# A change to a kernel

A Trainium2 kernel in Tile. Each change is traced through the code before it is run; then its result is given, and at the end why.

## The inputs

From the reference program:

~~~python
D_MODEL = 1024
BATCH = 1
SEQ = 1024
DEPTH = 2
N_MIXERS = 2
N_ATTN_LAYERS = (DEPTH + N_MIXERS - 1) // N_MIXERS
N_GMLP_LAYERS = DEPTH // N_MIXERS
HEAD_DIM = 64
N_HEADS = D_MODEL // HEAD_DIM
N_KV_HEADS = N_HEADS // 4
KV_GROUP = N_HEADS // N_KV_HEADS
Q_WIDTH = N_HEADS * HEAD_DIM
KV_WIDTH = N_KV_HEADS * HEAD_DIM
QKV_WIDTH = Q_WIDTH + 2 * KV_WIDTH
Q_BLOCK = 128
ROPE_THETA = 10000.0
ROPE_PAIRS_AXIS = HEAD_DIM // 4
GRID_W = 64
GMLP_FFN = 6 * D_MODEL
GMLP_HALF = GMLP_FFN // 2
GMLP_CHUNK = 128
GMLP_GROUPS = 16
GMLP_GROUP_WIDTH = GMLP_HALF // GMLP_GROUPS
MLP_HIDDEN = 4 * D_MODEL
N_MOD = 6
EPS = 1e-6
kernel_name = "hybrid_gqa_gmlp_adaln_encoder"
_drawn_inputs = setup_inputs
def setup_inputs(seed: int = 0) -> dict:
    key = jax.random.key(seed)
    ks = jax.random.split(key, 20)
    def nrm(k, shape, scale):
        return jax.random.normal(k, shape, jnp.float32) * scale
    return {
        "x": nrm(ks[0], (BATCH, SEQ, D_MODEL), 1.0),
        "c": nrm(ks[1], (BATCH, D_MODEL), 1.0),
        "ada_w": nrm(ks[2], (DEPTH, D_MODEL, N_MOD * D_MODEL), 0.5 * D_MODEL ** -0.5),
        "ada_b": nrm(ks[3], (DEPTH, N_MOD * D_MODEL), 0.01),
        "norm1_g": 1.0 + nrm(ks[4], (DEPTH, D_MODEL), 0.05),
        "norm2_g": 1.0 + nrm(ks[5], (DEPTH, D_MODEL), 0.05),
        "attn_w_qkv": nrm(ks[6], (N_ATTN_LAYERS, D_MODEL, QKV_WIDTH), D_MODEL ** -0.5),
        "attn_q_norm_g": 1.0 + nrm(ks[7], (N_ATTN_LAYERS, HEAD_DIM), 0.05),
        "attn_k_norm_g": 1.0 + nrm(ks[8], (N_ATTN_LAYERS, HEAD_DIM), 0.05),
        "attn_w_o": nrm(ks[9], (N_ATTN_LAYERS, Q_WIDTH, D_MODEL), Q_WIDTH ** -0.5),
        "gmlp_w_in": nrm(ks[10], (N_GMLP_LAYERS, D_MODEL, GMLP_FFN), D_MODEL ** -0.5),
        "gmlp_b_in": nrm(ks[11], (N_GMLP_LAYERS, GMLP_FFN), 0.01),
        "gmlp_ln_g": 1.0 + nrm(ks[12], (N_GMLP_LAYERS, GMLP_HALF), 0.05),
        "gmlp_ln_b": nrm(ks[13], (N_GMLP_LAYERS, GMLP_HALF), 0.01),
        "gmlp_w_s": nrm(ks[14], (N_GMLP_LAYERS, GMLP_GROUPS, GMLP_CHUNK, GMLP_CHUNK), GMLP_CHUNK ** -0.5),
        "gmlp_b_s": 1.0 + nrm(ks[15], (N_GMLP_LAYERS, GMLP_GROUPS, GMLP_CHUNK), 0.05),
        "gmlp_w_out": nrm(ks[16], (N_GMLP_LAYERS, GMLP_HALF, D_MODEL), GMLP_HALF ** -0.5),
        "mlp_w_in": nrm(ks[17], (DEPTH, D_MODEL, MLP_HIDDEN), D_MODEL ** -0.5),
        "mlp_w_out": nrm(ks[18], (DEPTH, MLP_HIDDEN, D_MODEL), MLP_HIDDEN ** -0.5),
    }
def setup_inputs(seed=0):
    import zlib
    import numpy as np
    out = dict(_drawn_inputs(seed))
    spreads = {}
    factors = {'norm1_g': 3.169,
     'attn_q_norm_g': 8.0,
     'attn_k_norm_g': 8.0,
     'gmlp_b_in': 8.0,
     'gmlp_ln_g': 5.684,
     'gmlp_ln_b': 48.039,
     'gmlp_b_s': 5.513}
    for name, (base, spread) in spreads.items():
        noise = np.random.default_rng([zlib.crc32(name.encode()), seed]).standard_normal(out[name].shape)
        drawn = base * np.exp(spread * noise) if base else spread * noise
        out[name] = __import__('jax').numpy.asarray(drawn.astype(out[name].dtype))
    for name, factor in factors.items():
        out[name] = (out[name] * factor).astype(out[name].dtype)
    return out
~~~

## The kernel

This version passes the check below. Parts that the changes do not touch are left out, as marked.

~~~python
import math
from contextlib import ExitStack
import numpy as np
import concourse.bass as bass
import concourse.tile as tile
from concourse import mybir
from concourse._compat import with_exitstack
from concourse.masks import make_identity
F32 = mybir.dt.float32
F32R = mybir.dt.float32r
AF = mybir.ActivationFunctionType
ALU = mybir.AluOpType
AX = mybir.AxisListType
PSUM = bass.MemoryType.PSUM
P = 128
D = 1024
KT = 8
SEQ = 1024
HALF = 512
NH = 16
NKV = 4
HD = 64
EPS = 1e-6
CB = 512
INS = (
    "xT", "cond", "cols", "ada", "adan", "wqkv", "qkg", "wo", "wu", "wv", "bv", "ws", "wsn", "bs", "wgo", "wi",
    "wm", "rope", "sel",
)
@with_exitstack
def encoder_kernel(ctx: ExitStack, tc: tile.TileContext, t: dict, out: bass.AP):
    nc = tc.nc
    V, S, G, T = nc.vector, nc.scalar, nc.gpsimd, nc.tensor
    const = ctx.enter_context(tc.tile_pool(name="const", bufs=1))
    small = ctx.enter_context(tc.tile_pool(name="small", bufs=3))
    mem = ctx.enter_context(tc.tile_pool(name="mem", bufs=1))
    uid = [0]
    def nm(s):
        uid[0] += 1
        return f"{s}_{uid[0]}"
    def pin(ins):
        tc.keep_in_program_order(ins)
    pinned = [False]
    def hold(ins):
        if pinned[0]:
# ... lines 45 to 50 stand in the diff
    def cut(n):
        if part:
            part["es"].close()
        es = ExitStack()
        part.update(es=es, n=n, pool=es.enter_context(tc.tile_pool(name=nm("part"), bufs=1)))
    def cwide(dt=F32, shape=(1024,)):
        return part["pool"].tile([P] + list(shape), dt, tag="c", name=nm("c"), bufs=4)
    def cslot(dt=F32):
        return part["pool"].tile([P, 512], dt, tag="c", name=nm("c"), bufs=8)
    def wide(tag, dt=F32, shape=(1024,)):
        if tag == "c":
            return cwide(dt, shape)
        return mem.tile([P] + list(shape), dt, tag=tag, name=nm(tag), bufs=SLOTS[tag])
    def f32(ap):
        return ap.bitcast(F32)
    ident = const.tile([P, P], F32, name="ident")
    make_identity(nc, ident)
    identr = const.tile([P, P], F32R, name="identr")
    V.tensor_copy(identr, ident)
    ones = const.tile([P, P], F32, name="ones")
    V.memset(ones, 1.0)
    epst = const.tile([P, 1], F32, name="epst")
    V.memset(epst, EPS)
    mhalf = const.tile([P, 1], F32, name="mhalf")
    V.memset(mhalf, -0.5)
    kw = (KT, P)
    plan = [(("wo", m), kw) for m in (*range(KT), *range(WA))]
    issued = []
    def issue_w():
        key, shape = plan[len(issued)]
        raw = wide("w", F32, shape)
        src = t[key[0]]
# ... lines 83 to 85 left out
        hi = wide("s", F32R, shape)
        lo = wide("s", F32R, shape)
        S.copy(hi, raw)
        G.tensor_tensor(lo, raw, f32(hi), ALU.subtract)
# ... lines 90 to 96 left out
        k, hi, lo = issued[i]
# ... lines 98 to 106 left out
    amod = const.tile([P, 2, 2, KT], F32, name="amod")
    ngb = const.tile([P, KT], F32, name="ngb")
    cond = []
    def mod_raw(layer, j, k, tag):
        raw = wide(tag)
        return raw, nc.sync.dma_start(raw, t["ada"][layer, j * KT + k])
    def mod_load(layer, j, k, tag="w", late=True, raw=None):
# ... lines 114 to 118 left out
        ins = V.scalar_tensor_tensor(raw, raw, 1.0, cond[0], ALU.mult, ALU.mult, accum_out=acc)
        b = adab[:, layer, j, k : k + 1]
        hold(ins)
# ... lines 122 to 124 left out
        elif j == 0:
            hold(S.activation(acc, acc, AF.Identity, bias=b))
        else:
            hold(V.scalar_tensor_tensor(amod[:, layer, 0, k : k + 1], acc, ng[:, layer, 0, k : k + 1],
                                        ngb[:, k : k + 1], ALU.mult, ALU.add))
    def mod_scale(layer, which, k):
        V.scalar_tensor_tensor(amod[:, layer, which, k : k + 1], mod[:, layer, 3 * which + 1, k : k + 1],
                               1.0, ng[:, layer, which, k : k + 1], ALU.add, ALU.mult)
    pending = [(0, j, k) for j in (2, 4, 3) for k in range(KT)]
    late = [(0, 5, k) for k in range(KT)] + [(1, j, k) for j in (2, 3, 5) for k in range(KT)]
    class Slabs:
# ... lines 136 to 139 left out
        def ahead(self, n):
            while self.load and len(self.raw) < n:
                g, dt = self.load.pop(0)
                self.raw[(g, dt)] = wide("w")
                nc.sync.dma_start(self.raw[(g, dt)], t["adan"][g[0], g[1], dt])
        def step(self, bank, go):
# ... lines 146 to 153 left out
            if dt == 0:
                self.acc[g] = wide("s")
                pin(G.tensor_scalar(self.acc[g], raw, condc[:, 0:1], None, ALU.mult))
            else:
                pin(G.tensor_scalar(raw, raw, condc[:, dt : dt + 1], None, ALU.mult))
                pin(G.tensor_tensor(self.acc[g], self.acc[g], raw, ALU.add))
            if dt == KT - 1:
                self.ends.append((self.n + 3, g))
        def end(self, g, bank):
# ... lines 163 to 168 left out
            if j in (1, 4):
                which = j // 3
                V.scalar_tensor_tensor(amod[:, layer, which], mod[:, layer, j], 1.0, ng[:, layer, which],
                                       ALU.add, ALU.mult)
    slabs = Slabs([(1, 1), (1, 0), (1, 4)])
    def mod_ahead():
        layer, j, k = pending.pop(0)
        raw = wide("w")
        pin(nc.sync.dma_start(raw, t["ada"][layer, j * KT + k]))
        def rest():
            acc = mod[:, layer, j, k : k + 1]
            pin(V.scalar_tensor_tensor(raw, raw, 1.0, cond[0], ALU.mult, ALU.mult, accum_out=acc))
# ... lines 181 to 190 left out
    def rsqrt_small(ms, n):
        r = small.tile([P, n], F32, tag="r", name=nm("r"))
        if n <= 8:
            G.tensor_tensor(r, ms, mhalf.broadcast_to([P, n]), ALU.pow)
            return r
        y = small.tile([P, n], F32, tag="y", name=nm("y"), bufs=2)
        S.activation(y, ms, AF.Sqrt)
        hold(V.reciprocal(y, y))
        e = small.tile([P, n], F32, tag="e", name=nm("e"), bufs=2)
        hold(V.scalar_tensor_tensor(e, y, -0.5, y, ALU.mult, ALU.mult))
        hold(V.tensor_tensor(e, e, ms, ALU.mult))
        hold(V.scalar_tensor_tensor(r, e, 1.5, y, ALU.add, ALU.mult))
        return r
    class SquareSum:
        def __init__(self):
            self.acc = None
        def add(self, xk, eng=V):
            sq = slot()
            hold(S.activation(sq, xk, AF.Square))
            if self.acc is None:
                self.acc = sq
            else:
                hold(eng.tensor_tensor(self.acc, self.acc, sq, ALU.add))
            return sq
    def norm_rstd(sqs, bank):
        return norm_rb(norm_ss(sqs, bank), bank)
    def norm_ss(sqs, bank):
        acc = sqs.acc
        ps = bank("ss")[:, :4]
        for j in range(4):
            hold(T.matmul(ps[:, j : j + 1], acc[:, j * P : (j + 1) * P], ones[:, 0:1], start=True, stop=True))
        return norm_r(ps)
    def norm_st(sqs, bank):
        ps = bank("ss")
        for j in range(4):
            hold(T.transpose(ps[:, j * P : (j + 1) * P], sqs.acc[:, j * P : (j + 1) * P], ident))
        ss = small.tile([P, 4], F32, tag="ss", name=nm("ss"), bufs=1)
        hold(V.tensor_reduce(ss, ps.rearrange("p (j f) -> p j f", j=4), AX.X, ALU.add))
        return norm_r(ss)
    def norm_r(ps):
        ms = small.tile([P, 4], F32, tag="ms", name=nm("ms"))
        hold(V.tensor_scalar(ms, ps, 1.0 / D, EPS, ALU.mult, ALU.add))
        r = rsqrt_small(ms, 4)
        return r
    def norm_rb(r, bank, keep=False):
        ps = bank("rb")
        for j in range(4):
            hold(T.transpose(ps[:, j * P : (j + 1) * P], r[:, j : j + 1].broadcast_to([P, P]), ident))
        if keep:
            return ps
        rb = slot()
# ... lines 242 to 250 stand in the diff
        return hi
    def norm_lo(u, hi, layer, which, k):
        lo = slot(F32R)
        hold(V.scalar_tensor_tensor(lo, u, mod[:, layer, 3 * which, k : k + 1], f32(hi), ALU.add, ALU.subtract))
        return hi, lo
    def norm_hl(u, layer, which, k):
        return norm_lo(u, norm_hi(u, layer, which, k), layer, which, k)
    def norm_apply(xt, layer, which, rb):
        us, hs = [], []
        for k in range(KT + 1):
            if k < KT:
                us.append(norm_u(xt[k], layer, which, k, rb))
# ... lines 263 to 270 stand in the diff
    def norm_h(xk, layer, which, k, rb, eng):
        u = slot()
        eng.tensor_tensor(u, xk, rb, ALU.mult)
        S.activation(u, u, AF.Identity, scale=amod[:, layer, which, k : k + 1],
                     bias=mod[:, layer, 3 * which, k : k + 1])
        return u
    def forms_a(xt, layer, which, rb):
        f = {"raw": {}}
        def step(k):
            if k < KT:
                f["raw"][k] = norm_h(xt[k], layer, which, k, rb, G if k in NA else V)
            if k:
                f[("1" if k < 5 else "2", (k - 1) % 4)] = split(f["raw"][k - 1])
        f["todo"] = [lambda k=k: step(k) for k in range(KT + 1)]
        return f
    def more(f, n=1, left=0):
        while f["todo"] and (n > 0 or (left is not None and len(f["todo"]) > left)):
            f["todo"].pop(0)()
            n -= 1
    def forms_b(f, xt, layer, which, rb, order, apart=False):
        raw = f.pop("raw")
        src = {q: [None] * 4 for q in "345678"}
        src["4"] = [raw[kt + 4] for kt in range(4)]
        b12, b22, t3 = src["5"], src["3"], src["7"]
        def h(kt):
            b12[kt] = norm_h(xt[kt], layer, which, kt, rb, V)
            b22[kt] = norm_h(xt[kt + 4], layer, which, kt + 4, rb, V)
        def forms(kt):
            if kt == 0:
                h(0)
            if kt < 3:
                h(kt + 1)
            b11, b21 = raw.pop(kt), raw.pop(kt + 4)
# ... lines 304 to 310 stand in the diff
                subtract("54")
        def subtract(qs):
            for q in qs:
                while left[q]:
                    a, b = left[q].pop(0)
# ... lines 316 to 322 stand in the diff
                subtract(q)
            later(q)
        left = {"5": [], "4": []}
        return [lambda kt=kt: forms(kt) for kt in range(4)] + [lambda q=q: last(q) for q in order]
    def winograd(wsrc, npair, f, sink, first=0, hook=None, begin=None):
        kept = min(first, 2)
        loads = [2 * p for p in range(kept)] + [2 * p + 1 for p in range(kept)]
        loads += list(range(2 * kept, 2 * npair))
        raws = {}
        passing = {}
        def load():
            if loads:
                m = loads.pop(0)
                raws[m] = wide("w")
                nc.sync.dma_start(raws[m], wsrc(m))
        def load_passing(q, p):
            if kept <= p < first and q in "12":
                passing[(q, p)] = slot()
                i = 4 * int(q) - 4
                nc.sync.dma_start(passing[(q, p)], wsrc(2 * p)[:, i : i + 4])
        units = [(q, p) for q in "12" for p in range(first)]
        early = len(units)
        for p in range(npair):
            units += [(q, p) for q in ("65473" if p < first else "1265473")]
        sf = {}
        def half(p, q):
            i = int(q[1]) - 1
            return raws[2 * p + int(q[0]) - 1][:, i * 512 : (i + 1) * 512]
        def prep(i):
            q, p = units[i]
            if i + TA < early:
                load_passing(*units[i + TA])
            if (q, p) in passing:
                sf[(q, p)] = split(passing.pop((q, p)))
                return
            w_ = wide("s", F32R)
            hi, lo = w_[:, :512], w_[:, 512:]
# ... lines 360 to 424 left out
                more(f, 0, 4 if i == 0 else 0)
            run(*units[i])
            if hook:
                hook(i)
    cut(4)
    def load_x(hf, k):
        x_ = xslot()
        nc.sync.dma_start(x_, t["xT"][k * P : (k + 1) * P, hf * HALF : (hf + 1) * HALF])
        return x_
    p_x = ctx.enter_context(tc.tile_pool(name="p_x", bufs=4, space=PSUM))
    def bank_x(s, shape=(P, 512), dt=F32):
        return p_x.tile(list(shape), dt, tag="mm", name=nm(s))
    def bank_y(s, shape=(P, 512), dt=F32):
        return p_y.tile(list(shape), dt, tag="mm", name=nm(s))
    rowsum = const.tile([P, 8, NH], F32, name="rowsum")
    es_a = ctx.enter_context(ExitStack())
    ps_s = es_a.enter_context(tc.tile_pool(name="ps_s", bufs=2, space=PSUM))
    def bank_s(s, shape=(P, 512), dt=F32):
        return ps_s.tile([P, SEQ], dt, tag="s", name=nm(s))[: shape[0], : shape[1]]
    qn = {}
    kst = {}
    vt = {}
    deferred = {}
    if True:
        wq = {}
        def qkv_w(cb, kp, eng, keep=False):
            raw = qkv_hi(cb, kp, keep)
            for i in range(2):
                qkv_lo(cb, kp, raw, i, eng)
        def qkv_hi(cb, kp, keep):
            raw = wide("c", F32, (2, CB))
# ... lines 456 to 462 stand in the diff
                hold(S.copy(hi, raw[:, i]))
                wq[(cb, 2 * kp + i)] = (hi, lo)
            return raw
        def qkv_lo(cb, kp, raw, i, eng):
            hi, lo = wq[(cb, 2 * kp + i)]
            hold(eng.tensor_tensor(lo, raw[:, i], f32(hi), ALU.subtract))
        def qkv_w2(kp):
            lo = wide("c", F32R, (2, CB))
            for i in range(2):
                raw, hi = xslot(), slot(F32R)
                nc.sync.dma_start(raw, t["wqkv"][2, kp][:, i])
                hold(S.copy(hi, raw))
                hold(V.tensor_tensor(lo[:, i], raw, f32(hi), ALU.subtract))
                wq[(2, 2 * kp + i)] = (hi, lo[:, i])
        def qkv_mm(cb, kp, ps, hp, part=(0, 1)):
            for i in part:
                k = 2 * kp + i
                wh, wl = wq[(cb, k)]
                for j in range(4):
                    hh = hp[k][0][:, j * P : (j + 1) * P]
                    hl = hp[k][1][:, j * P : (j + 1) * P]
                    hold(T.matmul(ps[j], hh, wh, start=k == 0, stop=False))
                    hold(T.matmul(ps[j], hh, wl, start=False, stop=False))
                    hold(T.matmul(ps[j], hl, wh, start=False, stop=k == KT - 1))
        def banks(y):
            if not y:
                return [bank_x("qkv") for _ in range(4)]
            r = []
            for _ in range(2):
                b = ps_s.tile([P, SEQ], F32, tag="s", name=nm("qkv"))
                r += [b[:, :512], b[:, 512:]]
            return r
        def k_copies(ps):
            raws = []
            for jj in range(2):
                raw = slot()
                for i in range(2):
# ... lines 500 to 509 stand in the diff
        def values(hf, ps):
            for j in range(4):
                v_ = slot(F32R)
                vv = v_.rearrange("p (g s d) -> p g s d", g=NKV, s=2)
                pv = ps[j][:, 256:].rearrange("p (g d) -> p g d", g=NKV)
                S.copy(vv[:, :, 0], pv)
                pin(V.tensor_tensor(vv[:, :, 1], pv, f32(vv[:, :, 0]), ALU.subtract))
                vt[hf * 4 + j] = v_
        def heads(ap, nt=1):
            return ap.rearrange("p (t h d) -> p t h d", t=nt, d=HD)
        def qk_sums(src):
            ss = small.tile([P, len(src), 8], F32, tag="qss", name=nm("qss"))
            for j in range(len(src)):
                sq = slot()
# ... lines 524 to 546 stand in the diff
        def q_rope(hf, cb, src, r, js, add=None):
            for j in js:
                d = qk_rope(src[j], 0, hf * 4 + j, 1, V, add)
# ... lines 550 to 556 stand in the diff
                qk_scale(kd[j], r, j)
        def q_stage(qq, g):
            qh = []
            for j in range(2):
                q_ = qn[(2 * qq + j, g // 2)]
                src = q_[:, (g % 2) * 256 : (g % 2) * 256 + 256].rearrange("p (h d) -> p h d", h=4)
                d_ = slot(F32R)
                dv = d_.rearrange("p (h s d) -> p h s d", h=4, s=2)
                G.tensor_copy(dv[:, :, 0], src)
                G.tensor_tensor(dv[:, :, 1], src, f32(dv[:, :, 0]), ALU.subtract)
                qh.append(d_)
            return qh
        def kstacks(hf, kd, bank):
            for gp in range(2):
                pt = bank("kt")
                for j in range(4):
                    src = kd[j // 2][:, (j % 2) * 256 + gp * P : (j % 2) * 256 + (gp + 1) * P]
                    T.transpose(pt[:, j * P : (j + 1) * P], src, ident)
                for i in range(2):
                    a, b = 64 * i, 64 - 64 * i
                    hi, lo = xslot(F32R), xslot(F32R)
                    S.copy(hi[a : a + 64], pt[a : a + 64])
                    V.tensor_tensor(lo[a : a + 64], pt[a : a + 64], f32(hi[a : a + 64]), ALU.subtract)
                    S.copy(hi[b : b + 64], f32(hi[a : a + 64]))
                    S.copy(lo[b : b + 64], f32(lo[a : a + 64]))
                    kst[(2 * gp + i, hf, 0)], kst[(2 * gp + i, hf, 1)] = hi, lo
        row = wide("c")
        nc.sync.dma_start(row[0:1, :], t["cond"])
        S.activation(row[0:1, :], row[0:1, :], AF.Silu)
        xs = [load_x(0, k) for k in range(KT)]
        cond[:] = [wide("s")]
        def stay(n, src):
            dm = bank_s("dm")
            for _ in range(n):
                hold(T.matmul(dm[:, :P], ones, src[:, :P], start=True, stop=True))
# ... lines 592 to 594 left out
        for i in range(2):
            cps.append(bank_x("cb"))
            hold(T.matmul(cps[i], ones[0:1, :], row[0:1, i * 512 : (i + 1) * 512], start=True, stop=True))
# ... lines 598 to 603 left out
        for i in range(2):
            hold(S.copy(cond[0][:, i * 512 : (i + 1) * 512], cps[i]))
        hold(S.activation(condc, condc, AF.Silu))
        hold(V.scalar_tensor_tensor(ngb, adab[:, 0, 1], 1.0, ng[:, 0, 0], ALU.add, ALU.mult))
# ... lines 608 to 616 left out
        rb = slot()
        hs = []
        def first_h(k):
# ... lines 620 to 623 left out
            u = norm_u(xs[k], 0, 0, k, rb if k else rbp)
            hi = norm_hi(u, 0, 0, k)
            if k == 0:
                hold(S.copy(rb, rbp))
# ... lines 628 to 647 left out
        def tables_load():
            cs = [slot(), slot()]
# ... lines 650 to 652 left out
            for i in range(2):
                for s in range(2):
                    nc.sync.dma_start(gb[:, (2 * i + s) * HD : (2 * i + s + 1) * HD],
                                      t["qkg"][i, s : s + 1].broadcast_to([P, HD]))
            return cs, gb
        def tables(cs, gb):
            for i in range(2):
                row = []
                for s in range(2):
                    r_ = slot()
                    g_ = gb[:, (2 * i + s) * HD : (2 * i + s + 1) * HD]
                    hold(V.scalar_tensor_tensor(
                        r_.rearrange("p (a d) -> p a d", d=HD),
                        cs[s].rearrange("p (a d) -> p a d", d=HD),
                        0.125 if i == 0 else 1.0,
                        g_.unsqueeze(1).broadcast_to([P, 8, HD]), ALU.mult, ALU.mult))
# ... lines 669 to 688 left out
        ps = banks(True)
        qkv_mm(2, 0, ps, hs)
        r1 = q_copies(pq, xslot)
# ... lines 692 to 707 left out
        rr = q_sums(r1)
# ... lines 709 to 711 left out
        r2 = q_copies(ps)
# ... lines 713 to 728 left out
        rr2 = q_sums(r2)
        qkv_mm(1, 3, pq, hs1)
        r3 = q_copies(pq)
        q_rope(0, 2, r2, rr2, (0, 1))
        ps = banks(False)
        qkv_mm(2, 0, ps, hs1)
        rr = q_sums(r3)
        q_rope(0, 2, r2, rr2, (2, 3))
        r1 = r3
        qkv_mm(2, 1, ps, hs1)
    x = [[None] * KT, [None] * KT]
    on = {}
    sel = []
    ot = {}
    rT = {}
    def load_sel():
        for i in range(2):
            raw = slot(F32, (32, 512))
            nc.sync.dma_start(raw, t["sel"][:, i * 512 : (i + 1) * 512])
            sel.append(raw)
    def copy_sel():
        for i in range(2):
            s_ = slot(F32R, (32, 512))
            pin(S.copy(s_, sel[i]))
            sel[i] = s_
    def wo_sums(hf):
        ri = small.tile([P, 4, NH], F32, tag="ri", name=nm("ri"), bufs=1)
        V.reciprocal(ri, rowsum[:, 4 * hf : 4 * hf + 4])
        rs = small.tile([P, 4, 2, NH], F32R, tag="rs", name=nm("rs"), bufs=1)
        V.tensor_copy(rs[:, :, 0], ri)
        V.tensor_tensor(rs[:, :, 1], ri, f32(rs[:, :, 0]), ALU.subtract)
        pt = bank_x("rt", (32, 512), F32R)
        for j in range(4):
            T.transpose(pt[:, j * P : (j + 1) * P], rs[:, j].rearrange("p s h -> p (s h)"), identr)
        rT[hf] = slot(F32R, (32, 512))
        S.copy(rT[hf], f32(pt))
    def wo_prep(hf, dt):
        pb = bank_x("bc")
# ... lines 767 to 773 stand in the diff
    def wo_mm(m, halves, bank):
        wh, wl = load_w("wo", m)
        ps = {hf: bank("wo") for hf in halves}
        for hf in halves:
            for k in range(KT):
                hi, lo = on[(k, hf)]
                T.matmul(ps[hf], wh[:, k], hi, start=k == 0, stop=False)
                T.matmul(ps[hf], wh[:, k], lo, start=False, stop=False)
                T.matmul(ps[hf], wl[:, k], hi, start=False, stop=k == KT - 1)
        for hf in halves:
            V.scalar_tensor_tensor(x[hf][m], ps[hf], mod[:, 0, 2, m : m + 1], x[hf][m], ALU.mult, ALU.add)
            (sqA, sqB)[hf].add(x[hf][m])
    sqA, sqB = SquareSum(), SquareSum()
    with ExitStack() as es:
        def q_trans(qh, hp, qst, bank=bank_x):
            pt = bank("qt", dt=F32R)
            for h in range(2):
                for j in range(2):
                    pin(T.transpose(pt[:, (2 * h + j) * P : (2 * h + j + 1) * P],
                                    qh[j][:, (2 * hp + h) * P : (2 * hp + h + 1) * P], identr))
            d_ = slot(F32R)
            pin(S.copy(d_, f32(pt)))
            qst.append(d_)
        class Unit:
            pass
        def s_stage(u, j):
            ps = ps_s.tile([P, SEQ], F32, tag="s", name=nm("s"))
            lhs = u.qst[u.h4 // 2][:, ((u.h4 % 2) * 2 + j) * P : ((u.h4 % 2) * 2 + j + 1) * P]
            for sh in range(2):
                for s in range(2):
                    pin(T.matmul(ps[:, sh * 512 : (sh + 1) * 512], lhs, kst[(u.g, sh, s)],
# ... lines 805 to 807 left out
            u.s.append((ps, mx))
        def e_stage(u, j):
            ps, mx = u.s[j]
            p_ = wide("c")
            pin(S.activation(p_, ps, AF.Exp, bias=mx,
                             accum_out=rowsum[:, 2 * u.qq + j, u.head : u.head + 1]))
            u.p.append(p_)
        def t_stage(u, sp):
            pt = bank_x("t")
            for s in range(2):
                for j in range(2):
                    pin(T.transpose(pt[:, (2 * s + j) * P : (2 * s + j + 1) * P],
                                    u.p[j][:, (2 * sp + s) * P : (2 * sp + s + 1) * P], ident))
            hi = slot(F32R)
            pin(S.copy(hi, pt))
            u.t.append((pt, hi))
        def h_stage(u, sp):
            pt, hi = u.t[sp]
            lo = slot(F32R)
            pin(V.tensor_tensor(lo, pt, f32(hi), ALU.subtract))
            u.pt.append((hi, lo))
        def v_stage(u, sp):
            if sp == 0:
                u.po = bank_x("o", (P, 256))
            hi, lo = u.pt[sp]
            for s in range(2):
                st = 2 * sp + s
                for part, src in ((0, hi), (1, lo)):
                    pin(T.matmul(u.po, vt[st][:, u.g * P : (u.g + 1) * P], src[:, s * 256 : (s + 1) * 256],
                                 start=st == 0 and part == 0, stop=st == 7 and part == 1))
            if sp < 3:
# ... lines 839 to 845 stand in the diff
            pin(S.copy(dst, u.po[b : b + 64]))
            src = slot()[a : a + 64, :256]
            pin(S.copy(src, u.po[a : a + 64]))
            u.fin = (dst, src)
        def f_stage(u, _):
            dst, src = u.fin
            pin(G.tensor_tensor(dst, src, dst, ALU.add))
        stages = dict(s=s_stage, e=e_stage, t=t_stage, h=h_stage, v=v_stage, f=f_stage)
        units = []
        for qq in range(4):
            for g in range(NKV):
                for h4 in range(4):
                    u = Unit()
                    u.qq, u.g, u.h4, u.head = qq, g, h4, 4 * g + h4
                    u.s, u.p, u.t, u.pt = [], [], [], []
                    units.append(u)
        nu = len(units)
        late_mods = []
        nxt = []
        q_trans(qh, 0, nxt, bank_s)
        q_trans(qh, 1, nxt, bank_s)
        qkv_mm(2, 2, ps, hs1)
        units[0].qst = nxt
        s_stage(units[0], 0)
        e_stage(units[0], 0)
        qkv_mm(2, 3, ps, hs1, (0,))
        s_stage(units[0], 1)
        e_stage(units[0], 1)
        qkv_mm(2, 3, ps, hs1, (1,))
        r2 = q_copies(ps)
# ... lines 876 to 882 stand in the diff
            qn[(4 + j, 1)] = d
        def late_rope1(j):
            d = qk_rope(r1[j], 0, 4 + j, 1, G)
            qk_scale(d, rr1, j)
            qn[(4 + j, 0)] = d
        for j in range(4):
            deferred[10 + j] = lambda j=j: late_rope1(j)
            deferred[2 + 2 * j] = lambda j=j: late_sums(j)
            deferred[3 + 2 * j] = lambda j=j: late_rope(j)
        del hs, hs1, xs, xs1, rb, rb1, ps, pk, pq, rk, kd, sq0, sq1, wq, r3
        for i in range(nu + 2):
            u0 = units[i] if i < nu else None
            u1 = units[i - 1] if 0 < i <= nu else None
            u2 = units[i - 2] if i > 1 else None
            if u0:
                if i % 4 == 0:
                    qst, nxt = nxt, []
                u0.qst = qst
            for op in ORDER.split():
                f, w, j = op[0], int(op[1]), int(op[2])
                if f == "m":
                    if i in deferred:
                        deferred.pop(i)()
                    elif i == WO_AT - 6:
                        load_sel()
                    elif WO_AT <= i < WO_AT + 10:
                        if i == WO_AT:
                            copy_sel()
                        elif i == WO_AT + 1:
                            wo_sums(0)
                        else:
# ... lines 914 to 938 left out
    class Out:
# ... lines 940 to 963 left out
                for kt in range(4):
                    at(i + kt - FS - FA, self.load_f, self.units[i][:2] + (kt,))
            for i in range(0, self.n, 4):
                for kt in range(4):
                    at(i + kt - FS, self.split_f, self.units[i][:2] + (kt,))
            for i in range(self.n):
                at(i - LO, self.prep, i)
            for i, (b, q, p) in enumerate(self.units):
                if q in "67" and b < last:
                    at(i - LO + KD, self.store_kept, b, "5" if q == "6" else "3", p)
            self.todo = sorted(todo, key=lambda e: e[:2])
        def ahead(self, i):
            while self.todo and self.todo[0][0] <= i:
                _, _, fn, args = self.todo.pop(0)
                fn(*args)
        def load_w(self, b, c, p):
            a = slot()
            nc.sync.dma_start(a, self.wsrc[b, int(c[0]) - 1, int(c[1]) - 1, p // 2][:, p % 2])
            self.w[(b, c, p)] = a
        def load_w2(self, b, c, s):
            a = wide("wc"[b == self.nblk - 1], F32, (2, 512))
            nc.sync.dma_start(a, self.wsrc[b, int(c[0]) - 1, int(c[1]) - 1, s])
            for i in range(2):
                self.w[(b, c, 2 * s + i)] = a[:, i]
        def load_kept(self, *k):
            self.w[k] = slot()
            nc.sync.dma_start(self.w[k], self.kept[k])
        def store_kept(self, *k):
            nc.sync.dma_start(self.kept[k], self.w.pop(k))
        def load_f(self, k):
            b, q, kt = k
# ... lines 995 to 1001 stand in the diff
            e = G if b else V
            if q == "6":
                e.tensor_tensor(a21, a21, a22, ALU.add)
                self.w[(b, "5", p)] = self.w.pop((b, "21", p))
                e.tensor_tensor(a11, a21, a11, ALU.subtract)
            elif q == "7":
                e.tensor_tensor(a12, a12, a11, ALU.subtract)
                self.w[(b, "3", p)] = self.w.pop((b, "12", p))
                e.tensor_tensor(a11, a22, a11, ALU.subtract)
                del self.w[(b, "11", p)]
            elif q == "4":
                del self.w[(b, "22", p)]
            src = self.w.pop((b, q, p)) if q in "53" else {"1": a11, "2": a12, "6": a11, "4": a22, "7": a11}[q]
            w_ = wide("s", F32R)
            hi, lo = w_[:, :512], w_[:, 512:]
            self.sf[i] = hi, lo
            S.copy(hi, src)
            V.tensor_tensor(lo, src, f32(hi), ALU.subtract)
        def run(self, hook=None, done=None):
            for i in range(self.n):
                self.ahead(i)
                b, q, p = self.units[i]
                hi, lo = self.sf.pop(i)
                last = self.nblk - 1
                begin, end = q in "12" or q in "53" and b == last, q not in "53" or b == last - 1
                key = ("1" if q in "674" else q, p)
                if begin:
                    self.ps[key] = (bank_y if q in "23" else bank_x)("out")
                ps = self.ps[key] if not end or q in "167" else self.ps.pop(key)
                for kt in range(4):
                    th, tl = self.f[(b, q, kt)]
# ... lines 1033 to 1050 left out
        def add(self, hf, j, p, v):
            m = 2 * p + j
            V.scalar_tensor_tensor(x[hf][m], v, self.gate[:, m : m + 1], x[hf][m], ALU.mult, ALU.add)
        def take(self, i, b, q, p, ps, done):
# ... lines 1055 to 1066 left out
            if q == "1":
                if b:
                    add(0, 0, ps)
                else:
                    acc[(q, p)] = slot()
# ... lines 1072 to 1076 left out
            elif b == 0:
                acc[(q, p)] = slot()
# ... lines 1079 to 1086 left out
    def spread(tiles, dst, spare, eng):
        b11, b12, b21, b22 = (tiles[a] for a in ((0, 0), (0, 1), (1, 0), (1, 1)))
        t3 = spare()
        eng.tensor_tensor(t3, b22, b12, ALU.subtract)
        eng.tensor_tensor(b12, b12, b11, ALU.subtract)
        eng.tensor_tensor(b11, b22, b12, ALU.subtract)
        eng.tensor_tensor(b21, b21, b11, ALU.subtract)
        return [lambda: nc.sync.dma_start(dst["7"], t3), lambda: nc.sync.dma_start(dst["5"], b12),
                lambda: nc.sync.dma_start(dst["6"], b11), lambda: nc.sync.dma_start(dst["4"], b21)]
# ... lines 1096 to 1098 left out
        return [{q: dram.tile([P, 512], F32, name=nm("hf")) for q in OUT_FORMS} for _ in range(n)]
    xd = [[dram.tile([P, 512], F32, name=nm("xd")) for _ in range(KT)] for _ in range(2)]
    def spill(hf, ks=range(KT)):
# ... lines 1102 to 1108 left out
    class Halves:
# ... lines 1110 to 1125 left out
        def step(self):
# ... lines 1127 to 1133 left out
            for h in range(2):
                pin(V.scalar_tensor_tensor(raw[h], raw[h], 1.0, self.cond[h], ALU.mult, ALU.mult,
# ... lines 1136 to 1139 left out
    def mlp(layer, fs, sqs, done, hook):
# ... lines 1141 to 1145 left out
        def sink(c, m, hf):
# ... lines 1147 to 1151 left out
            if q:
# ... lines 1153 to 1155 left out
                elif q == "2" and p < FIRST:
                    quad[(m - 1, 0)] = slot()
                    nc.sync.dma_start(quad[(m - 1, 0)], hidden[p]["1"])
            else:
                tiles = {(j, h): quad.pop((m + j, h)) for j in range(2) for h in range(2)}
                stores.extend(spread(tiles, hidden[p], slot, V))
# ... lines 1162 to 1227 left out
    def add_sq(hf, m):
        sq[hf].add(x[hf][m], V if hf else G)
    def norm_hook(layer, which, bank):
        dg = []
        def hook(m):
# ... lines 1233 to 1235 left out
            elif m == HK + 2:
                fg.append(forms_a(x[0], layer, which, norm_rb(dg[0], bank)))
# ... lines 1238 to 1256 left out
    def wino_v(f, hook):
        raws = {}
        def load(p, i, half):
            odd = p % 2
            for kp in (2 * half, 2 * half + 1):
                tag = "wc"[i ^ (odd and i != half)]
                raws[(p, i, kp)] = wide(tag)
# ... lines 1264 to 1268 left out
        def prep(p, q, kt):
            w_ = wide("s", F32R)
            hi, lo = w_[:, :512], w_[:, 512:]
# ... lines 1272 to 1274 left out
            if q == "6":
                src = xslot()
                e = G if p else V
                e.tensor_tensor(a11, a11, a21, ALU.subtract)
                V.tensor_tensor(src, a22, a11, ALU.subtract)
                if p:
                    G.tensor_tensor(a12, a12, src, ALU.subtract)
                else:
                    third.append((a12, src))
            elif q == "5":
                G.tensor_tensor(a21, a21, a22, ALU.add)
# ... lines 1286 to 1290 left out
        def sink(c, cb, tt):
            S.activation(c, c, AF.Gelu)
            nc.scalar.dma_start(vd[cb][tt // 2][:, :, tt % 2].rearrange("e p c -> p e c"),
                                c.rearrange("p (e c) -> p e c", e=2))
            stats.append(lambda: V.bn_stats(st[:, tt, cb], c))
        cur = {}
        stats = []
        def done(p, q, ps):
# ... lines 1299 to 1309 left out
            dst = cur[to]
            def read(j):
                V.tensor_tensor(dst[j], ps[j], other[j], ALU.add)
                if q in "2734":
                    sink(dst[j], 2 * p + (q in "74"), j + 4 * (q in "73"))
# ... lines 1315 to 1320 left out
        banks_v, third, waiting = {}, [], []
# ... lines 1322 to 1325 left out
        for i, (p, q, kt) in enumerate(units):
# ... lines 1327 to 1362 left out
        for a, src in ((ws, t["ws"][:, i * 512 : (i + 1) * 512]),
                       (bb, t["bs"][:, i * 512 : (i + 1) * 512].broadcast_to([P, 512]))):
            a[i] = xslot()
            nc.sync.dma_start(a[i], src)
    def consts(i):
        ps = bank_y("rs")
        for j in range(4):
            T.transpose(ps[:, j * P : (j + 1) * P], wsum[:, 4 * i + j : 4 * i + j + 1].broadcast_to([P, P]), ident)
        tiles = [xslot(), xslot()]
        for ct in range(6 * i, 6 * i + 6):
            bt[ct] = tiles[(ct % 6) // 4][:, (ct % 6 % 4) * P : (ct % 6 % 4 + 1) * P]
            for g, a, n in pieces[ct]:
                V.scalar_tensor_tensor(
                    bt[ct][a : a + n], ps[a : a + n, (g % 4) * P : (g % 4 + 1) * P], lnb[a : a + n, ct : ct + 1],
                    bb[i][a : a + n, (g % 4) * P : (g % 4 + 1) * P], ALU.mult, ALU.add)
    wsum = const.tile([P, 16], F32, name="wsum")
    wsn = {}
    def sums_load(i):
        wsn[i] = slot()
# ... lines 1382 to 1384 left out
    def gmlp(f, sqB, done, hook):
# ... lines 1386 to 1407 left out
        ms = small.tile([P, 8], F32, tag="ms", name=nm("ms"))
        V.tensor_scalar(ms, mv[:, :, 1], EPS, None, ALU.add)
        r = rsqrt_small(ms, 8)
        nmr = small.tile([P, 8], F32, tag="nmr", name=nm("nmr"))
        V.scalar_tensor_tensor(nmr, mv[:, :, 0], -1.0, r, ALU.mult, ALU.mult)
# ... lines 1413 to 1427 left out
        def mix(ct, hf):
# ... lines 1429 to 1435 left out
            w_ = cslot()
            V.scalar_tensor_tensor(
                w_.rearrange("p (n q) -> p n q", n=4), ps.rearrange("p (n q) -> p n q", n=4),
                lng[:, ct : ct + 1], bt[ct].unsqueeze(1).broadcast_to([P, 4, P]), ALU.mult, ALU.add)
            mixed[(ct, hf)] = w_
        def times(p, j, hf):
            w_ = mixed[(2 * p + j, hf)]
            (V if p == 11 else G).tensor_tensor(w_, w_, us.pop((2 * p + j, hf)), ALU.mult)
            q = early((j, hf))
            if q:
                stores.append(lambda: nc.sync.dma_start(uv[p][q], w_))
        def spread_uv(p):
# ... lines 1448 to 1450 left out
            stores.extend(spread(tiles, uv[p], xslot, V if p == 11 else G))
# ... lines 1452 to 1472 left out
        n = 12 * 7
        def at_u(i):
            upto(i)
            if stores:
                stores.pop(0)()
            out_.ahead(i - n)
        upto(-1)
        for _ in winograd(lambda m: t["wu"][m], 12, f, sink, 0, at_u):
            pass
        load_xs(*XL[-1])
        def at_out(i):
            upto(n + i)
            if stores:
                stores.pop(0)()
            if i == CUT:
                cut(4)
            if i in XL:
                load_xs(*XL[i])
            if i >= out_.n - out_.tail:
                hook(i - out_.n + out_.tail)
            if i == out_.n - PRE:
                next(mlp1)
        out_.run(at_out, done)
    sqB = sq[1]
    sq[1] = SquareSum()
    mlp1_fs, mlp1_sqs = [None], [sq[1]]
    mlp1 = mlp(1, mlp1_fs, mlp1_sqs, lambda *a: store(*a), None)
    gmlp(fg[0], sqB, add_sq, norm_hook(1, 1, bank_y))
    def store(hf, m):
        nc.sync.dma_start(out[m * P : (m + 1) * P, hf * HALF : (hf + 1) * HALF], x[hf][m])
    mlp1_fs[0] = fg[1]
# ... lines 1504 to 1510 stand in the diff
LAV = 3
MT = ("w", "w", "w", "w", "w", "c", "w", "c")
SD = 15
TA = 3
FIRST = 6
OUT_PRE = 6
FS = 5
FA = 3
LO = 3
KD = 3
CUT = 8
MX = 2
LW = 5
SW = 3
WA = 6
LW2 = 2
HK = 3
LK = 4
HB = (2, 1)
HR = (2, 1)
HBV = 1
PRE = 2
WO_AT = 53
MODS = 32
RQ = 3
RW = 2
NA = (7,)
WOM = (0, 2, 1, 1, 2, 3, 4, 1)
PREP = ((0, 1, 2), (3, 4, 5), (6, 7))
ORDER = "s00 v20 t10 q10 h10 t11 e00 s01 h11 t12 h12 v21 t13 e01 h13 v22 v23 q00 f20 m00"
def _pack(inp):
# ... lines 1542 to 1550 left out
    perm = np.concatenate([np.arange(0, HD, 2), np.arange(1, HD, 2)])
    hp = (np.arange(20)[:, None] * HD + perm[None]).reshape(-1)
# ... lines 1553 to 1579 left out
    t["rope"] = rope.reshape(2, 8, P, HD).transpose(0, 2, 1, 3).reshape(2, P, 512)
# ... lines 1581 to 1602 left out
~~~

## The check

Each version is built for the chip and then run in the instruction-level simulator with its race detector on. The run must end, and the outputs must be finite and agree with the reference within bounds. A version can fail by a data race, a semaphore race, a deadlock, NaN or inf, wrong values, a read of memory that it has not written, or a refusal by the build. The simulator fills memory that was never written with NaN and refuses most reads of bytes that still belong to an earlier tile. Tile gives a tile its slot at its first write; tiles of one tag take their slots in the order in which the code first writes them, while other ready work may be reordered; a deadlock over slots is found when the kernel is built.

## Change 1, to the kernel above

~~~diff
--- before.py
+++ after.py
@@ -45,6 +45,9 @@
             pin(ins)
     def slot(dt=F32, shape=(P, 512)):
         return mem.tile(list(shape), dt, tag="t", name=nm("t"), bufs=SLOTS["t"])
+    def pair(dt=F32R):
+        w_ = wide("d", dt)
+        return w_[:, :512], w_[:, 512:]
     def xslot(dt=F32):
         return mem.tile([P, 512], dt, tag="x", name=nm("x"), bufs=SLOTS["x"])
     part = {}
@@ -242,9 +245,8 @@
         S.copy(rb, ps)
         return rb
     def norm_u(xk, layer, which, k, rb):
-        u = slot()
-        hold(V.scalar_tensor_tensor(u, xk, amod[:, layer, which, k : k + 1], rb, ALU.mult, ALU.mult))
-        return u
+        hold(V.scalar_tensor_tensor(xk, xk, amod[:, layer, which, k : k + 1], rb, ALU.mult, ALU.mult))
+        return xk
     def norm_hi(u, layer, which, k):
         hi = slot(F32R)
         hold(S.activation(hi, u, AF.Identity, bias=mod[:, layer, 3 * which, k : k + 1]))
@@ -263,8 +265,8 @@
             if k:
                 hs.append(norm_hl(us[k - 1], layer, which, k - 1))
         return hs
-    def split(src, eng=None):
-        hi, lo = slot(F32R), slot(F32R)
+    def split(src, eng=None, home=None):
+        hi, lo = home() if home else (slot(F32R), slot(F32R))
         S.copy(hi, src)
         (eng or V).tensor_tensor(lo, src, f32(hi), ALU.subtract)
         return hi, lo
@@ -304,7 +306,7 @@
             t3[kt], t2 = slot(), slot()
             V.tensor_tensor(t3[kt], b22[kt], b12[kt], ALU.subtract)
             V.tensor_tensor(t2, b11, t3[kt], ALU.add)
-            f[("6", kt)] = split(t2)
+            f[("6", kt)] = split(t2, None, pair)
             left["5"].append((b12[kt], b11))
             left["4"].append((b21, t2))
             if not apart:
@@ -316,7 +318,7 @@
                     V.tensor_tensor(a, a, b, ALU.subtract)
         def later(q):
             for kt in range(4):
-                f[(q, kt)] = split(src[q][kt])
+                f[(q, kt)] = split(src[q][kt], None, pair if q == "5" else None)
                 src[q][kt] = None
         def last(q):
             if q in left:
@@ -456,7 +458,7 @@
             nc.sync.dma_start(raw, t["wqkv"][cb, kp])
             for i in range(2):
                 if not keep:
-                    hi, lo = slot(F32R), slot(F32R)
+                    hi, lo = pair()
                 else:
                     hl = wide("s" if kp < 2 else "w", F32R)
                     hi, lo = hl[:, :CB], hl[:, CB:]
@@ -500,10 +502,15 @@
                     S.copy(raw[:, i * 256 : (i + 1) * 256], ps[2 * jj + i][:, :256])
                 raws.append(raw)
             return raws
-        def q_copies(ps, home=slot):
+        def q_copies(ps, home=None):
             raws = []
             for j in range(4):
-                raw = home()
+                if home:
+                    raw = home()
+                else:
+                    if j % 2 == 0:
+                        w_ = wide("s")
+                    raw = w_[:, (j % 2) * 512 : (j % 2) * 512 + 512]
                 S.copy(raw, ps[j])
                 raws.append(raw)
             return raws
@@ -524,23 +531,24 @@
                 S.activation(sq, src[j], AF.Square)
                 hold(V.tensor_reduce(ss[:, j], sq.rearrange("p (h d) -> p h d", d=HD), AX.X, ALU.add))
             return ss
-        def qk_rope(src, i, tt, nt=1, eng=V, add=None):
+        def qk_rope(src, i, tt, nt=1, eng=V, add=None, keep=False):
             def tab(s, a, n):
                 c = rt[i][s][:, tt * HD : (tt + nt) * HD].rearrange("p (t d) -> p t d", t=nt)[:, :, a : a + n]
                 return c.unsqueeze(2).broadcast_to([P, nt, 8 // nt, n])
-            dst, t2 = slot(), slot()
-            xv, tv = heads(src, nt), heads(t2, nt)
-            hold(eng.tensor_tensor(heads(dst, nt), xv, tab(0, 0, HD), ALU.mult))
+            dst = slot()
+            xv, dv = heads(src, nt), heads(dst, nt)
             for a, b in ((0, 32), (32, 0)):
-                hold(eng.tensor_tensor(tv[:, :, :, a : a + 32], xv[:, :, :, b : b + 32], tab(1, a, 32), ALU.mult))
-            hold((add or eng).tensor_tensor(dst, dst, t2, ALU.add))
+                hold(eng.tensor_tensor(dv[:, :, :, a : a + 32], xv[:, :, :, b : b + 32], tab(1, a, 32), ALU.mult))
+            a_ = slot() if keep else src
+            hold(eng.tensor_tensor(heads(a_, nt), xv, tab(0, 0, HD), ALU.mult))
+            hold((add or eng).tensor_tensor(dst, dst, a_, ALU.add))
             return dst
-        def qk_rstd(ss):
+        def qk_rstd(ss, eng=V):
             ms = ss.rearrange("p a b -> p (a b)")
-            hold(V.tensor_scalar(ms, ms, 1.0 / HD, EPS, ALU.mult, ALU.add))
+            hold(eng.tensor_scalar(ms, ms, 1.0 / HD, EPS, ALU.mult, ALU.add))
             return rsqrt_small(ms, ms.shape[1])
-        def q_sums(src):
-            return qk_rstd(qk_sums(src))
+        def q_sums(src, eng=V):
+            return qk_rstd(qk_sums(src), eng)
         def qk_scale(dst, r, j):
             h8 = dst.rearrange("p (h d) -> p h d", d=HD)
             G.tensor_tensor(h8, h8, r[:, j * 8 : (j + 1) * 8].unsqueeze(2).broadcast_to([P, 8, HD]), ALU.mult)
@@ -550,7 +558,7 @@
                 qk_scale(d, r, j)
                 qn[(hf * 4 + j, cb - 1)] = d
         def k_rows(hf, src):
-            return [qk_rope(src[j], 1, hf * 4 + 2 * j, 2) for j in range(2)]
+            return [qk_rope(src[j], 1, hf * 4 + 2 * j, 2, keep=True) for j in range(2)]
         def k_scale(kd, src):
             r = qk_rstd(qk_sums(src))
             for j in range(2):
@@ -767,7 +775,7 @@
         T.matmul(pb, sel[dt // 4][:, (dt % 4) * P : (dt % 4 + 1) * P], rT[hf], start=True, stop=True)
         o_ = ot.pop((dt, hf))
         V.tensor_tensor(o_, o_, pb, ALU.mult)
-        hi, lo = slot(F32R), slot(F32R)
+        hi, lo = pair() if hf else (slot(F32R), slot(F32R))
         S.copy(hi, o_)
         (G, V)[hf].tensor_tensor(lo, o_, f32(hi), ALU.subtract)
         on[(dt, hf)] = (hi, lo)
@@ -839,7 +847,7 @@
                 return
             dt, hf = u.head // 2, u.qq // 2
             if (dt, hf) not in ot:
-                ot[(dt, hf)] = slot()
+                ot[(dt, hf)], ot[(dt + 1, hf)] = pair(F32)
             a = (u.head % 2) * 64
             b = 64 - a
             dst = ot[(dt, hf)][a : a + 64, (u.qq % 2) * 256 : (u.qq % 2) * 256 + 256]
@@ -876,7 +884,7 @@
         rr2 = {}
         r1, rr1 = list(r1), rr
         def late_sums(j):
-            rr2[j] = q_sums(r2[j : j + 1])
+            rr2[j] = q_sums(r2[j : j + 1], G)
         def late_rope(j):
             d = qk_rope(r2[j], 0, 4 + j, 1, G)
             qk_scale(d, rr2[j], 0)
@@ -995,7 +1003,7 @@
             self.raw[k] = slot()
             nc.sync.dma_start(self.raw[k], self.forms[4 * b + kt][q])
         def split_f(self, k):
-            self.f[k] = split(self.raw.pop(k))
+            self.f[k] = split(self.raw.pop(k), None, pair)
         def prep(self, i):
             b, q, p = self.units[i]
             a11, a12, a21, a22 = (self.w.get((b, c, p)) for c in ("11", "12", "21", "22"))
@@ -1504,7 +1512,7 @@
     for _ in mlp1:
         pass
     part["es"].close()
-SLOTS = {"t": 58, "x": 16, "w": 4, "s": 5}
+SLOTS = {"t": 42, "x": 16, "w": 4, "s": 5, "d": 8}
 AHEAD = 1
 STAY = (10, 6, 6, 4, 6, 4)
 LA = 3
~~~

### Trace

1. Hunks in order.
   - `pair()`: a new helper giving one `[P, 1024]` tile of tag "d", returned as two 512-wide halves.
   - `norm_u`: writes into `xk` instead of a fresh "t" tile.
   - `split`: optional `home` for its hi/lo tiles.
   - `forms_b`: forms "6" and "5" go to pairs.
   - `qkv_hi` without `keep`: one pair for each of its two `i`.
   - `q_copies`: default home becomes two wide "s" tiles for four rows.
   - `qk_rope`: `t2` is gone; the rotated part goes to `dst` and the straight product overwrites `src` unless `keep`.
   - `qk_rstd`/`q_sums`: engine argument; `late_sums` uses G.
   - `k_rows`: `keep=True`.
   - `wo_prep`: hf 1 uses a pair.
   - `v_stage`: `ot` tiles for dt and dt+1 share one F32 pair.
   - `split_f`: pairs.
   - `SLOTS`: t 58 to 42, new d 8.

2. Space. Tag t loses 16 x 2048 = 32768 bytes per partition. Tag d adds 8 x 4096 = 32768. The sum is unchanged, so space gives no refusal.

3. Does `norm_u` destroy data read later? `norm_hi` and `norm_lo` read u, which is now xk, as intended. The sum of squares feeds `rb`, so it precedes the write. The residual comes from a separate list, `x = [[None] * KT, [None] * KT]`, and `del hs, hs1, xs, xs1` drops the old tiles. The lines that fill `x` are left out. Input and output share exact addresses, so the element order is harmless.

4. `qk_rope` in place. Both rotated reads of `xv` are issued before `a_ = src` is written, and Tile orders the write after those reads. The two rotated writes cover columns 0 to 31 and 32 to 63 of each head, so `dst` is fully written before the add. Late sums at i = 2, 4, 6, 8 precede late ropes at 3, 5, 7, 9. K rows keep their source, which `k_scale` still squares. This closes on `keep=True`.

5. Tag s during QKV. One slot is `cond[0]`. `r3` takes two and lives until `late_rope1` at i = 10 to 13. The final `r2` takes two and lives until i = 9. That makes 5 of 5. The earlier `r2` is finished by `q_rope(0, 2, r2, rr2, (2, 3))`. Where slabs and weight splits first ask for s inside the attention loop is left out, so nothing is concluded there.

6. `late_sums` on G: `ms` is the small SBUF tile `qss`, so no PSUM operand reaches GpSimd. It is a legal `tensor_scalar`.

7. `Out.split_f`. Group i is split at i-5 to i-2, while groups i-8 and i-4 hold 8 pairs. The new S copy waits for the matmuls of unit i-5. Those need weights whose `prep` ran three units earlier, so that wait is satisfied.

8. `forms_b`: four pairs for "6" and four for "5" make 8. At the end of a `winograd` the last units are 1, 2, 6, 5, 4, 7, 3. The hook at n-5 follows the last "6" unit, so its four slots free exactly when group 0 of `Out` starts splitting. The count holds.

9. `ot` in `v_stage`. Heads rise 0 to 15 within each qq, so dt = 0 creates (0,hf) and (1,hf), dt = 2 creates (2,hf) and (3,hf), and so on. That is four pairs for hf 0 (qq 0, 1) and four for hf 1 (qq 2, 3). With all 16 halves live, d is full at 8 of 8. The hf 0 `wo_prep` takes its outputs from t and only reads `ot`, so four pairs free afterwards.

10. `wo_prep(dt, 1)`: does each result find a d slot? It runs `o_ = ot.pop((dt, hf))`, multiplies, then `hi, lo = pair()`, `S.copy(hi, o_)` and `lo = o_ - hi`. A whole pair is taken per dt, while two dt values share one `ot` pair.
    - At the start, four `ot` pairs are live and four slots are free.
    - dt 0, 1: two taken. `ot` pair 0/1 then frees. Live: 3 `ot` + 2 `on`.
    - dt 2, 3: live 2 `ot` + 4 `on`.
    - dt 4, 5: at dt 5, before release, 2 `ot` + 6 `on` = 8. After it, 1 + 6.
    - dt 6: 1 `ot` (6/7) + 7 `on` = 8. The `ot` pair stays, because half 7 is unread.
    - dt 7: a ninth tile is needed. Its first write, `S.copy(hi, o_)`, reads the `ot` pair that would have to be freed first.

11. Can an `on` pair free before dt 7? `wo_mm` loops `for k in range(KT)` over `on[(k, hf)]` for every m. Each `on[(k, 1)]` is therefore read again by the last m, whose weights wait for "s" slots that an earlier m frees only after its k = 7 matmuls. Those need `on[(7, 1)]`. No hf 1 pair can be released before the ninth is written.

12. Would another prep order help? Whichever dt comes last, its own `o_` sits in a live `ot` pair while seven `on` pairs are live. That is still nine against `"d": 8`. The omitted call lines cannot change the count, since `on[(k, 1)]` is written only in `wo_prep`. Before the change, `ot` and `on` drew on the 58-slot t pool, where an `ot` tile was half this size and freed alone.

13. Weighing. The circular wait is: the S copy waits for a d slot, the 6/7 `ot` pair waits for that copy and the following subtract, and the seven `on` pairs wait for matmuls that need the same copy's result. It holds on every schedule, and slot allocation is resolved while the kernel is built, before any value is computed. The other places close or rest on unseen lines. The forecast is a slot deadlock found by the build.

Verdict before the run: it deadlocks (chance of passing: 4 in 100).

### Result

The version deadlocked.

~~~text
DeadlockException: Deadlock detected!
Tile d_1816_7121 (needed by I-7122, InstTensorCopy from kernel.py::779) is waiting for a slot of tag 'd' of pool 'mem' (bufs=8); all of that tag's slots are held by d_1327_5341, d_1789_6994, d_1791_7000, d_1793_7006, d_1802_7057, d_1804_7063, d_1806_7069, d_1814_7115.
Tile w_1855_7393 (needed by I-7394, InstDMACopy from kernel.py::88) is waiting for a slot of tag 'w' of pool 'mem' (bufs=4); all of that tag's slots are held by w_1845_7317, w_1846_7321, w_1847_7325, w_1848_7329.
Tile s_1849_7331 (needed by I-7333, InstTensorCopy from kernel.py::91) is waiting for a slot of tag 's' of pool 'mem' (bufs=5); all of that tag's slots are held by s_11_110, s_1831_7209, s_1832_7210, s_1839_7256, s_1840_7257.
If the tiles on a line above must be live at the same time, raise bufs= for their tag or give some of them another tag.
  line 1606, in kernel: with tile.TileContext(nc) as tc:
~~~

## Trying a fix

Steps 10 to 12 found it. `d_1816` is the pair of dt 7, hf 1, stopped at `S.copy(hi, o_)`; `d_1327` is the `ot` pair 6/7, and the seven holders from `d_1789` to `d_1814` are `on` pairs 0 to 6. The repair must end the last read of `ot` before that copy.

~~~diff
--- before.py
+++ after.py
@@ -775,5 +775,8 @@
         T.matmul(pb, sel[dt // 4][:, (dt % 4) * P : (dt % 4 + 1) * P], rT[hf], start=True, stop=True)
         o_ = ot.pop((dt, hf))
-        V.tensor_tensor(o_, o_, pb, ALU.mult)
+        raw = o_
+        if hf and dt == KT - 1:
+            o_ = slot()
+        V.tensor_tensor(o_, raw, pb, ALU.mult)
         hi, lo = pair() if hf else (slot(F32R), slot(F32R))
         S.copy(hi, o_)
~~~

The product of dt 7, hf 1 now goes to a t tile, so the multiply is the last use of the 6/7 pair. That pair frees before `S.copy(hi, o_)`, and eight `on` pairs fit `"d": 8`. Space is unchanged. One short-lived t tile is added, and the message lists no tile waiting on t. The w and s waits likely follow from the stalled matmuls. The larger risk is a later count on d or t that this stall hid. Chance of passing: 66 in 100.

The patched version passed the check.

The pass confirms that freeing the 6/7 `ot` pair at the multiply breaks the circle. By the count, "d" is full with the eight `on` pairs; the pass does not show how near "t" comes to full, and the patched version was not run on a chip. The patch cures the fault and gives up only the in-place multiply at `dt` 7, hf 1. "must end the last read of `ot` before that copy" is too strong: putting the `hi` and `lo` of `dt` 7, hf 1 on two "t" tiles breaks this circle too.

## Why change 1 failed

The deciding rule is the build's, and the message applies it: a tile takes its slot at its first write, and waits while all slots of its tag are held. The code supplies the circle. Before the change `ot` and `on` tiles both came from `slot()`: each output was a tile of its own on the 58-slot tag "t" and freed alone, so no unread half kept a finished one.

On a chip. The build stops while the instructions are being ordered, so no program exists and nothing reaches a chip.

The trace in hindsight. The fault reported is the one forecast. Step 10 decided it with the count at `dt` 6 and 7; step 11 ruled out an early release of result pairs, and step 12 another order of preparation. Step 9 is wrong that the hf 0 `wo_prep` only reads `ot`: `V.tensor_tensor(o_, o_, pb, ALU.mult)` also writes it in place, which does not change the count. Step 5 left later "s" use to left-out lines. The patched version keeps the in-place `norm_u` and `qk_rope`, the wide "s" rows, the GpSimd sums and every use of `pair`, so its pass settles those doubts for the simulator.

To carry over. When a tile and the result computed from it share one tag, count slots at each iteration, the last included, with the sources not yet freed beside all earlier results still needed. Where one slot holds two sources, charge it until the last use of both.
